# A change to a kernel

A Trainium2 kernel in Tile. Each change is traced through the code before it is run; then its result is given, and at the end why.

## The reference

~~~python
import jax, jax.numpy as jnp
from jax import lax
import numpy as np
D_MODEL = 1024
BATCH = 1
SEQ = 2048
DEPTH = 1
CONV_WIDTH = D_MODEL
CONV_KERNEL = 31
HEAD_DIM = 64
N_Q_HEADS = 16
N_KV_HEADS = 4
GROUP = N_Q_HEADS // N_KV_HEADS
ATTN_WIDTH = N_Q_HEADS * HEAD_DIM
KV_WIDTH = N_KV_HEADS * HEAD_DIM
WINDOW = 128
BLOCK = 128
ROPE_THETA = 10000.0
RMS_EPS = 1e-5
LN_EPS = 1e-5
N_BRANCHES = 2
SECTION_WIDTHS = (
    2 * CONV_WIDTH,
    CONV_WIDTH,
    ATTN_WIDTH,
    KV_WIDTH,
    KV_WIDTH,
    ATTN_WIDTH,
    N_BRANCHES * D_MODEL,
)
SPLIT_POINTS = tuple(int(v) for v in np.cumsum(SECTION_WIDTHS)[:-1])
IN_WIDTH = sum(SECTION_WIDTHS)
kernel_name = "hybrid_conformer_conv_swa_sink_gated_block"
def rmsnorm(x, g):
    xf = x.astype(jnp.float32)
    y = xf * lax.rsqrt(jnp.mean(xf * xf, axis=-1, keepdims=True) + RMS_EPS)
    return (y * g.astype(jnp.float32)).astype(x.dtype)
def layernorm(x, g, b):
    xf = x.astype(jnp.float32)
    mu = jnp.mean(xf, axis=-1, keepdims=True)
    var = jnp.mean(jnp.square(xf - mu), axis=-1, keepdims=True)
    y = (xf - mu) * lax.rsqrt(var + LN_EPS)
    return (y * g.astype(jnp.float32) + b.astype(jnp.float32)).astype(x.dtype)
def rope(t, pos):
    inv_freq = ROPE_THETA ** (-jnp.arange(0, HEAD_DIM, 2, dtype=jnp.float32) / HEAD_DIM)
    ang = pos.astype(jnp.float32)[:, None] * inv_freq[None, :]
    cos = jnp.cos(ang)[None, :, None, :]
    sin = jnp.sin(ang)[None, :, None, :]
    tf = t.astype(jnp.float32)
    t1, t2 = jnp.split(tf, 2, axis=-1)
    out = jnp.concatenate([t1 * cos - t2 * sin, t2 * cos + t1 * sin], axis=-1)
    return out.astype(t.dtype)
def conformer_conv(glu_in, w_dw, b_dw, ln_g, ln_b):
    a, b = jnp.split(glu_in, 2, axis=-1)
    h = a * jax.nn.sigmoid(b)
    h = lax.conv_general_dilated(
        h, w_dw[:, None, :].astype(h.dtype), window_strides=(1,),
        padding=[(CONV_KERNEL - 1, 0)],
        dimension_numbers=("NWC", "WIO", "NWC"),
        feature_group_count=CONV_WIDTH) + b_dw
    h = layernorm(h, ln_g, ln_b)
    return jax.nn.silu(h)
def sliding_window_attention(q, k, v, sinks):
    B, S = q.shape[0], q.shape[1]
    nb = S // BLOCK
    qb = q.reshape(B, nb, BLOCK, N_KV_HEADS, GROUP, HEAD_DIM)
    def band(t):
        tb = t.reshape(B, nb, BLOCK, N_KV_HEADS, HEAD_DIM)
        prev = jnp.pad(tb, ((0, 0), (1, 0), (0, 0), (0, 0), (0, 0)))[:, :-1]
        return jnp.concatenate([prev, tb], axis=2)
    kb, vb = band(k), band(v)
    scores = jnp.einsum("bnqhgd,bnkhd->bnhgqk", qb, kb).astype(jnp.float32) * (HEAD_DIM ** -0.5)
    qi = jnp.arange(BLOCK)[:, None]
    kj = jnp.arange(2 * BLOCK)[None, :]
    rel = qi + BLOCK - kj
    in_window = (rel >= 0) & (rel < WINDOW)
    key_pos = jnp.arange(nb)[:, None, None] * BLOCK - BLOCK + kj[None]
    mask = in_window[None] & (key_pos >= 0)
    scores = jnp.where(mask[None, :, None, None], scores, jnp.float32(-1e30))
    sink = sinks.astype(jnp.float32).reshape(N_KV_HEADS, GROUP)[None, None, :, :, None, None]
    m = jnp.maximum(jnp.max(scores, axis=-1, keepdims=True), sink)
    p = jnp.exp(scores - m)
    denom = jnp.sum(p, axis=-1, keepdims=True) + jnp.exp(sink - m)
    probs = (p / denom).astype(v.dtype)
    out = jnp.einsum("bnhgqk,bnkhd->bnqhgd", probs, vb)
    return out.reshape(B, S, ATTN_WIDTH)
def setup_inputs(seed: int = 0) -> dict:
    key = jax.random.key(seed)
    ks = jax.random.split(key, 13)
    f32 = jnp.float32
    x = jax.random.normal(ks[0], (BATCH, SEQ, D_MODEL), f32)
    norm_g = 1.0 + 0.02 * jax.random.normal(ks[1], (DEPTH, D_MODEL), f32)
    w_in = jax.random.normal(ks[2], (DEPTH, D_MODEL, IN_WIDTH), f32) * D_MODEL ** -0.5
    conv_dw_w = jax.random.normal(ks[3], (DEPTH, CONV_KERNEL, CONV_WIDTH), f32) * CONV_KERNEL ** -0.5
    conv_dw_b = 0.02 * jax.random.normal(ks[4], (DEPTH, CONV_WIDTH), f32)
    conv_ln_g = 1.0 + 0.02 * jax.random.normal(ks[5], (DEPTH, CONV_WIDTH), f32)
    conv_ln_b = 0.02 * jax.random.normal(ks[6], (DEPTH, CONV_WIDTH), f32)
    w_conv_out = jax.random.normal(ks[7], (DEPTH, CONV_WIDTH, D_MODEL), f32) * CONV_WIDTH ** -0.5
    attn_sinks = 0.5 * jax.random.normal(ks[8], (DEPTH, N_Q_HEADS), f32)
    w_attn_out = jax.random.normal(ks[9], (DEPTH, ATTN_WIDTH, D_MODEL), f32) * ATTN_WIDTH ** -0.5
    w_out = jax.random.normal(ks[10], (DEPTH, D_MODEL, D_MODEL), f32) * D_MODEL ** -0.5
    final_norm_g = 1.0 + 0.02 * jax.random.normal(ks[11], (D_MODEL,), f32)
    return {"x": x, "norm_g": norm_g, "w_in": w_in, "conv_dw_w": conv_dw_w,
            "conv_dw_b": conv_dw_b, "conv_ln_g": conv_ln_g, "conv_ln_b": conv_ln_b,
            "w_conv_out": w_conv_out, "attn_sinks": attn_sinks, "w_attn_out": w_attn_out,
            "w_out": w_out, "final_norm_g": final_norm_g}
def reference(x, norm_g, w_in, conv_dw_w, conv_dw_b, conv_ln_g, conv_ln_b,
              w_conv_out, attn_sinks, w_attn_out, w_out, final_norm_g):
    B, S = x.shape[0], x.shape[1]
    pos = jnp.arange(S, dtype=jnp.int32)
    for l in range(DEPTH):
        h = rmsnorm(x, norm_g[l])
        proj = jnp.einsum("bsd,de->bse", h, w_in[l])
        glu_in, conv_gate, q, k, v, attn_gate, merge_logits = jnp.split(proj, SPLIT_POINTS, axis=-1)
        c = conformer_conv(glu_in, conv_dw_w[l], conv_dw_b[l], conv_ln_g[l], conv_ln_b[l])
        y_conv = jnp.einsum("bsc,cd->bsd", c * jax.nn.silu(conv_gate), w_conv_out[l])
        q = rope(q.reshape(B, S, N_Q_HEADS, HEAD_DIM), pos)
        k = rope(k.reshape(B, S, N_KV_HEADS, HEAD_DIM), pos)
        v = v.reshape(B, S, N_KV_HEADS, HEAD_DIM)
        a = sliding_window_attention(q, k, v, attn_sinks[l])
        y_attn = jnp.einsum("bsa,ad->bsd", a * jax.nn.silu(attn_gate), w_attn_out[l])
        gates = jax.nn.sigmoid(merge_logits)
        g_conv, g_attn = jnp.split(gates, 2, axis=-1)
        merged = g_conv * y_conv + g_attn * y_attn
        x = x + jnp.einsum("bsd,de->bse", merged, w_out[l])
    return rmsnorm(x, final_norm_g)
_drawn_inputs = setup_inputs
def setup_inputs(seed=0):
    import zlib
    import numpy as np
    out = dict(_drawn_inputs(seed))
    spreads = {}
    factors = {'norm_g': 8.0,
     'conv_dw_b': 25.215,
     'conv_ln_g': 108.55,
     'conv_ln_b': 106.38,
     'attn_sinks': 200.0,
     'final_norm_g': 22.616}
    for name, (base, spread) in spreads.items():
        noise = np.random.default_rng([zlib.crc32(name.encode()), seed]).standard_normal(out[name].shape)
        drawn = base * np.exp(spread * noise) if base else spread * noise
        out[name] = __import__('jax').numpy.asarray(drawn.astype(out[name].dtype))
    for name, factor in factors.items():
        out[name] = (out[name] * factor).astype(out[name].dtype)
    return out
~~~

## The kernel

This version passes the check below.

~~~python
from collections import deque
from contextlib import ExitStack
from itertools import cycle
import numpy as np
import concourse.bass as bass
import concourse.tile as tile
from concourse import mybir
from concourse._compat import with_exitstack
from concourse.masks import make_identity
F32 = mybir.dt.float32
F32R = mybir.dt.float32r
I32 = mybir.dt.int32
AF = mybir.ActivationFunctionType
ALU = mybir.AluOpType
AX = mybir.AxisListType
P = 128
S = 2048
D = 1024
KC = D // P
T = 1024
NSWEEP = S // T
NB = T // P
TH = 512
TAPS = 31
HALO = TAPS - 1
HD = 64
NH = 16
NKV = 4
GQ = NH // NKV
C_GLU_A, C_GLU_B, C_CGATE, C_Q, C_K, C_V, C_AGATE, C_MC, C_MA = (
    0, 1024, 2048, 3072, 4096, 4352, 4608, 5632, 6656)
HH = HD // 2
E_Q, E_K = 3072 // P, 4096 // P
NR = TAPS + 4
EPS = 1e-5
NEG = -1e30
MM_US = 0.2275
LN_LAT = (9.0, 15.0)
LN_EVERY = 2.4
GLU_AFTER = (0, 4, 8, 12, 16, 20, 24, 28)
CONV_EVERY = 2.0
ATT_EVERY = 13.4
LAT = (16.0, 12.0)
SCALE = HD ** -0.5
@with_exitstack
def hybrid_block(ctx: ExitStack, tc: tile.TileContext, x, par_d, w_in, w_conv, sinks, w_attn, w_out,
                 fin_g, rope_t, out):
    nc = tc.nc
    pe, act, dve, pool = nc.tensor, nc.scalar, nc.vector, nc.gpsimd
    const = ctx.enter_context(tc.tile_pool(name="const", bufs=1))
    slots = ctx.enter_context(tc.tile_pool(name="slots", bufs=1))
    stage = ctx.enter_context(tc.tile_pool(name="stage", bufs=4))
    work = ctx.enter_context(tc.tile_pool(name="work", bufs=2))
    mm_ps = ctx.enter_context(tc.tile_pool(name="mm_ps", bufs=3, space=bass.MemoryType.PSUM))
    tp_ps = ctx.enter_context(tc.tile_pool(name="tp_ps", bufs=3, space=bass.MemoryType.PSUM))
    sc_ps = ctx.enter_context(tc.tile_pool(name="sc_ps", bufs=1, space=bass.MemoryType.PSUM))
    dram = ctx.enter_context(tc.tile_pool(name="dram", bufs=1, space=bass.MemoryType.DRAM))
    x2, out2 = x[0], out[0]
    wout = w_out[0].rearrange("(k p) e -> p k e", p=P)
    def f(ap):
        return ap.bitcast(F32)
    H = [f"h{i}" for i in range(16)]
    A = [f"a{i}" for i in range(16)]
    C = [f"c{i}" for i in range(8)]
    WIDE = set(C) | {"a14", "a15", "h14", "h15"}
    def slot(tag, shape, dt, name):
        n = int(np.prod(shape[1:]))
        full = HALO + T + 2 if tag in WIDE else 1024
        t = slots.tile([P, full], dt, tag=tag, name=name)
        v = t[:, 0:n]
        if len(shape) == 3:
            v = v.rearrange("p (a b) -> p a b", b=shape[2])
        elif len(shape) == 4:
            v = v.rearrange("p (a b c) -> p a b c", b=shape[2], c=shape[3])
        return v
    def t2k(name, dt=F32):
        return work.tile([P, TH], dt, tag="t2k", name=name, bufs=5)
    rot = {}
    def next_of(key, tags):
        rot.setdefault(key, cycle(range(len(tags))))
        return tags[next(rot[key])]
    def load_first(half):
        xs = []
        for j in range(4):
            r0 = (4 * half + j) * P
            xs.append(slot(A[7 * half + j], [P, D], F32, f"xf{half}_{j}"))
            nc.sync.dma_start(out=xs[-1], in_=x2[r0:r0 + P, :])
        return xs
    x_first = load_first(0)
    ident_r = const.tile([P, P], F32R, name="ident_r")
    ident = f(ident_r)
    ident_0 = slot(A[4], [P, P], F32, "ident_0")
    make_identity(nc, ident_0)
    dve.tensor_copy(out=ident_r, in_=ident_0)
    ones_0 = slot(A[5], [P, P], F32, "ones_0")
    dve.memset(ones_0, 1.0 / D)
    ones = const.tile([P, P], F32R, name="ones")
    dve.tensor_copy(out=ones, in_=ones_0)
    causal = const.tile([P, P], F32, name="causal")
    dve.memset(causal, 1.0)
    pool.affine_select(out=causal, in_=causal, pattern=[[-1, P]], compare_op=ALU.is_ge, fill=0.0,
                       base=0, channel_multiplier=1)
    causal_i = causal.bitcast(I32).unsqueeze(1).broadcast_to([P, GQ, P])
    eps = const.tile([P, 2], F32, name="eps_t")
    dve.memset(eps, EPS)
    act.activation(out=eps[:, 1:2], in_=eps[:, 0:1], func=AF.Sqrt)
    eps = eps[:, 0:1]
    sink_bc = const.tile([P, NH], F32, name="sink_bc")
    nsink = const.tile([P, NH], F32, name="nsink")
    nc.sync.dma_start(out=sink_bc, in_=sinks.partition_broadcast(P).rearrange("p o h -> p (o h)"))
    dve.tensor_scalar(out=nsink, in0=sink_bc, scalar1=-1.0, scalar2=None, op0=ALU.mult)
    par = const.tile([P, KC, NR], F32, name="par")
    nc.sync.dma_start(out=par, in_=par_d)
    def tap(c, j):
        return par[:, c, j:j + 1]
    g_norm = par[:, :, TAPS:TAPS + 1]
    def cbias(c):
        return par[:, c, TAPS + 1:TAPS + 2]
    def lng(c):
        return par[:, c, TAPS + 2:TAPS + 3]
    def lnb(c):
        return par[:, c, TAPS + 3:TAPS + 4]
    glu_halo = const.tile([P, KC, HALO], F32, name="glu_halo")
    dve.memset(glu_halo, 0.0)
    spill = {n: dram.tile([NSWEEP * KC, P, T], F32, name=f"d_{n}")
             for n in ("att", "ag", "cg", "ma", "mc")}
    d_q = dram.tile([2, 2, P, S // P, GQ, P], F32, name="d_q")
    d_k = dram.tile([2, 2, P, S], F32, name="d_k")
    v_halo = const.tile([P, NKV, 2, HD], F32R, name="v_halo")
    class Line:
        t = 0.0
        late = []
        bg = deque()
        soon = deque()
        bg_t = 0.0
        every = 2.0
        def spend(self, us):
            self.t += us
            if self.soon:
                self.soon.popleft()()
            while True:
                if self.bg and self.bg_t <= self.t:
                    self.bg.popleft()()
                    self.bg_t += self.every
                    continue
                if not self.bg:
                    self.bg_t = max(self.bg_t, self.t)
                due = sorted((c for c in self.late if c[0] <= self.t), key=lambda c: c[0])
                for c in due:
                    if c[2]():
                        self.late.remove(c)
                        self.step(c[1], c[2])
                        break
                else:
                    return
        def step(self, chain, ok):
            got = next(chain, None)
            if got is not None:
                self.t += got[0]
                self.late.append((self.t + got[1], chain, ok))
        def start(self, chain, ok=lambda: True):
            self.step(chain, ok)
        def after(self, us, chain):
            self.late.append((self.t + us, chain, lambda: True))
        def finish_bg(self):
            while self.bg:
                self.bg.popleft()()
        def finish(self):
            self.finish_bg()
            while self.late:
                self.t = max(self.t, min(c[0] for c in self.late))
                self.spend(0.1)
        def run(self, items):
            held = None
            for item in items:
                item[0]()
                if held is not None:
                    for us in held[1]():
                        self.spend(us)
                held = item
            for us in held[1]():
                self.spend(us)
            self.finish()
    line = Line()
    def split_lo(out_, full, hi, eng):
        eng.tensor_tensor(out=out_, in0=full, in1=f(hi), op=ALU.subtract)
    def load_w(src, name):
        parts = []
        for kh in range(2):
            raw = stage.tile([P, 4, P], F32, tag="raw", name=f"raw_{name}{kh}")
            nc.sync.dma_start(out=raw, in_=src[:, 4 * kh:4 * kh + 4, :])
            hi = stage.tile([P, 4, P], F32R, tag="whi", name=f"whi_{name}{kh}")
            lo = stage.tile([P, 4, P], F32R, tag="wlo", name=f"wlo_{name}{kh}")
            act.copy(hi, raw)
            split_lo(lo, raw, hi, pool)
            parts.append((hi, lo))
        return lambda k: (parts[k // 4][0][:, k % 4, :], parts[k // 4][1][:, k % 4, :])
    def project(src, rhs, name, evac, halves=(0, 1)):
        got = {}
        def prefetch():
            got["w"] = load_w(src, name)
        def blocks():
            for half in halves:
                ps = mm_ps.tile([P, TH], F32, tag="mm", name=f"mm_{name}{half}")
                for k in range(KC):
                    whi, wlo = got["w"](k)
                    r = rhs(k, half)
                    for i, (a, b) in enumerate(((whi, r[:, 0, :]), (whi, r[:, 1, :]), (wlo, r[:, 0, :]))):
                        pe.matmul(out=ps, lhsT=a, rhs=b, start=(k == 0 and i == 0),
                                  stop=(k == KC - 1 and i == 2))
                    if k == KC - 1:
                        evac(half, ps)
                    yield 3 * MM_US
        def by_halves():
            return [project(src, rhs, f"{name}{h}", evac, (h,)) for h in range(2)]
        return prefetch, blocks, by_halves
    def put_split(dst, src32, lo_eng):
        act.copy(dst[:, 0, :], src32)
        split_lo(dst[:, 1, :], src32, dst[:, 0, :], lo_eng)
    def make_tiles(tags, half, name):
        return [slot(tags[half * 8 + k], [P, 2, TH], F32R, f"{name}{half}_{k}") for k in range(KC)]
    raw_tags = cycle(("raw", "whi", "wlo"))
    def raw_tile(name):
        return stage.tile([P, TH], F32, tag=next(raw_tags), name=name)
    def build_h(s, b, tiles):
        r0 = s * T + b * P
        xt, ss = [], work.tile([P, 2], F32, tag="ss", name=f"ss{s}_{b}")
        for i in range(2):
            xh = raw_tile(f"x{s}_{b}_{i}")
            nc.sync.dma_start(out=xh, in_=x2[r0:r0 + P, i * TH:(i + 1) * TH])
            act.activation(out=t2k(f"sq{s}_{b}_{i}"), in_=xh, func=AF.Square,
                           accum_out=ss[:, i:i + 1])
            xt.append(xh)
        rs = work.tile([P, 2], F32, tag="rs", name=f"rs{s}_{b}")
        dve.tensor_tensor(out=rs[:, 0:1], in0=ss[:, 0:1], in1=ss[:, 1:2], op=ALU.add)
        act.activation(out=rs[:, 1:2], in_=rs[:, 0:1], func=AF.Sqrt, bias=eps, scale=1.0 / D)
        dve.reciprocal(out=rs[:, 0:1], in_=rs[:, 1:2])
        for i in range(2):
            dve.tensor_scalar(out=xt[i], in0=xt[i], scalar1=rs[:, 0:1], scalar2=None, op0=ALU.mult)
        yield 0.0, 8.0
        for i in range(2):
            tp = tp_ps.tile([P, 4, P], F32, tag="tp", name=f"tpx{s}_{b}_{i}")
            for j in range(4):
                pe.transpose(out=tp[:, j, :], in_=xt[i][:, j * P:(j + 1) * P], identity=ident)
            hs = t2k(f"hs{s}_{b}_{i}").rearrange("p (a b) -> p a b", b=P)
            dve.tensor_tensor(out=hs, in0=tp, in1=g_norm[:, 4 * i:4 * i + 4, :].broadcast_to([P, 4, P]),
                              op=ALU.mult)
            c0 = (b % 4) * P
            for j in range(4):
                dst = tiles[4 * i + j]
                act.copy(dst[:, 0, c0:c0 + P], hs[:, j, :])
                split_lo(dst[:, 1, c0:c0 + P], hs[:, j, :], dst[:, 0, c0:c0 + P], dve)
            yield 0.44, (1.0 if i == 0 else 0.0)
    h_tags = [H, H[8:16] + A[0:8]]
    a_tags = [A, H[0:8] + A[8:16]]
    ht = [make_tiles(h_tags[0], 0, "hT0_"), None]
    def build_h_first(half, xs):
        ss = work.tile([P, 2, 4], F32, tag="ss0", name=f"ssf{half}")
        for j in range(4):
            xt = xs[j]
            sq = slot(C[j], [P, D], F32, f"sqf{half}_{j}")
            act.activation(out=sq, in_=xt, func=AF.Square, accum_out=ss[:, 0, j:j + 1])
            act.activation(out=ss[:, 1, j:j + 1], in_=ss[:, 0, j:j + 1], func=AF.Sqrt, bias=eps,
                           scale=1.0 / D)
            dve.reciprocal(out=ss[:, 0, j:j + 1], in_=ss[:, 1, j:j + 1])
            dve.tensor_scalar(out=xt, in0=xt, scalar1=ss[:, 0, j:j + 1], scalar2=None, op0=ALU.mult)
        yield 0.0, 6.0
        if half == 1:
            ht[1] = make_tiles(h_tags[0], 1, "hT0_")
        for k in range(KC):
            tp = tp_ps.tile([P, 4, P], F32, tag="tp", name=f"tpf{half}_{k}")
            for j in range(4):
                pe.transpose(out=tp[:, j, :], in_=xs[j][:, k * P:(k + 1) * P], identity=ident)
            d = ht[half][k].rearrange("p a (j t) -> p a j t", t=P)
            act.activation(out=d[:, 0], in_=tp, func=AF.Copy, scale=g_norm[:, k, :])
            dve.scalar_tensor_tensor(out=d[:, 1], in0=tp, scalar=g_norm[:, k, :], in1=f(d[:, 0]),
                                     op0=ALU.mult, op1=ALU.subtract)
            yield 0.44, 0.8
    def program():
        for s in range(NSWEEP):
            yield from sweep(s)
    def sweep(s):
        AT, HT = a_tags[s], h_tags[s]
        hT = ht if s == 0 else list(ht)
        def h_rhs(k, half):
            return hT[half][k]
        glu_slot = [C[7], C[6], C[5], C[4], AT[14], AT[15], C[7], AT[14]]
        glu, cv, conv_done = {}, {}, []
        csum = work.tile([P, T], F32, tag="ln0", name=f"csum{s}", bufs=1)
        def conv_ops(c):
            ops = []
            def first():
                cv[c] = slot(C[c], [P, T], F32, f"cv{s}_{c}")
                dve.tensor_scalar(out=cv[c], in0=glu[c][:, 0:T], scalar1=tap(c, 0), scalar2=cbias(c),
                                  op0=ALU.mult, op1=ALU.add)
            def nxt(j):
                dve.scalar_tensor_tensor(out=cv[c], in0=glu[c][:, j:j + T], scalar=tap(c, j),
                                         in1=cv[c], op0=ALU.mult, op1=ALU.add)
                if j == TAPS - 1:
                    if not conv_done:
                        pool.tensor_copy(out=csum, in_=cv[c])
                    else:
                        pool.tensor_tensor(out=csum, in0=csum, in1=cv[c], op=ALU.add)
                    conv_done.append(c)
                    if len(conv_done) == KC:
                        line.start(ln_chain())
            ops.append(first)
            for j in range(1, TAPS):
                ops.append(lambda j=j: nxt(j))
            return ops
        def glu_items(c):
            def ev_b(half, ps):
                if half == 0:
                    glu[c] = slot(glu_slot[c], [P, HALO + T], F32, f"glu{s}_{c}")
                    pool.tensor_copy(out=glu[c][:, 0:HALO], in_=glu_halo[:, c, :])
                o = HALO + half * TH
                act.activation(out=glu[c][:, o:o + TH], in_=ps, func=AF.Sigmoid)
            def ev_a(half, ps):
                g = glu[c][:, HALO + half * TH:HALO + (half + 1) * TH]
                dve.tensor_tensor(out=g, in0=ps, in1=g, op=ALU.mult)
                if half == 1:
                    if s + 1 < NSWEEP:
                        pool.tensor_copy(out=glu_halo[:, c, :], in_=glu[c][:, T:T + HALO])
                    line.bg.extend(conv_ops(c))
            return [project(w_in[C_GLU_B // P + c], h_rhs, f"gb{s}_{c}", ev_b),
                    project(w_in[C_GLU_A // P + c], h_rhs, f"ga{s}_{c}", ev_a)]
        def gate_item(kind, col, func, e):
            def ev(half, ps):
                g = t2k(f"{kind}{s}_{e}_{half}")
                act.activation(out=g, in_=ps, func=func)
                nc.sync.dma_start(out=spill[kind][s * KC + e, :, half * TH:(half + 1) * TH], in_=g)
            return project(w_in[col // P + e], h_rhs, f"{kind}{s}_{e}", ev)
        def load_gate(kind, e, half):
            g = t2k(f"l{kind}{s}_{e}_{half}")
            nc.sync.dma_start(out=g, in_=spill[kind][s * KC + e, :, half * TH:(half + 1) * TH])
            return g
        cs = {}
        def load_rope():
            for half in range(2):
                cs[half] = slot(AT[11 + half], [P, 2, TH], F32, f"cs{s}_{half}")
                t0 = s * T + half * TH
                nc.sync.dma_start(out=cs[half], in_=rope_t[:, :, t0:t0 + TH])
        def rope_items(name, e, store):
            first = {}
            def ev_a(half, ps):
                t = first[half] = slot(AT[4 + half], [P, 2, TH], F32, f"ra{s}_{name}_{half}")
                dve.tensor_tensor(out=t[:, 0, :], in0=ps, in1=cs[half][:, 0, :], op=ALU.mult)
                dve.tensor_tensor(out=t[:, 1, :], in0=ps, in1=cs[half][:, 1, :], op=ALU.mult)
            def ev_b(half, ps):
                a = first[half]
                b = slot(AT[6], [P, 2, TH], F32, f"rb{s}_{name}_{half}")
                dve.tensor_tensor(out=b[:, 1, :], in0=ps, in1=cs[half][:, 1, :], op=ALU.mult)
                dve.tensor_tensor(out=b[:, 0, :], in0=ps, in1=cs[half][:, 0, :], op=ALU.mult)
                pool.tensor_tensor(out=a[:, 0, :], in0=a[:, 0, :], in1=b[:, 1, :], op=ALU.subtract)
                pool.tensor_tensor(out=a[:, 1, :], in0=a[:, 1, :], in1=b[:, 0, :], op=ALU.add)
                for i in range(2):
                    hl = slot(next_of("hl", AT[7:11]), [P, 2, TH], F32R, f"hl{s}_{name}_{half}_{i}")
                    put_split(hl, a[:, i, :], dve)
                    store(i, half, f(hl))
            return [project(w_in[e], h_rhs, f"{name}a{s}", ev_a),
                    project(w_in[e + 1], h_rhs, f"{name}b{s}", ev_b)]
        def store_k(i, half, hl):
            t0 = s * T + half * TH
            nc.sync.dma_start(out=d_k[:, i, :, t0:t0 + TH].rearrange("a p t -> p a t"), in_=hl)
        def store_q(r):
            def store(i, half, hl):
                b0 = s * NB + 4 * half
                for a in range(2):
                    nc.sync.dma_start(out=d_q[a, i, :, b0:b0 + 4, r, :],
                                      in_=hl[:, a, :].rearrange("p (b t) -> p b t", t=P))
            return store
        vt = {}
        def v_item(i):
            def chain(half, vs):
                yield 0.0, 7.0
                tp = tp_ps.tile([P, 4, P], F32, tag="tp", name=f"tpv{s}_{i}_{half}")
                for j in range(4):
                    pe.transpose(out=tp[:, j, :], in_=vs[:, j * P:(j + 1) * P], identity=ident)
                for j in range(2):
                    bp = 2 * half + j
                    if i == 0:
                        vt[bp] = slot(AT[bp], [P, 2, NKV, 2 * HD], F32R, f"vt{s}_{bp}")
                    src = tp[:, 2 * j:2 * j + 2, :].rearrange("p b (g d) -> p b g d", d=HD)
                    hi, lo = (vt[bp][:, :, 2 * i:2 * i + 2, a * HD:(a + 1) * HD] for a in range(2))
                    act.copy(hi, src)
                    split_lo(lo, src, hi, dve)
                yield 0.44, 0.0
            def ev(half, ps):
                vs = t2k(f"vs{s}_{i}_{half}")
                act.copy(vs, ps)
                line.start(chain(half, vs))
            return project(w_in[C_V // P + i], h_rhs, f"v{i}{s}", ev)
        def v_of(g, b):
            if b < 0:
                return v_halo[:, g]
            return vt[b // 2][:, b % 2, g, :]
        done, qk = {}, {}
        def load_qk(n):
            if n >= NKV * NB:
                return
            g, b = divmod(n, NB)
            blk = s * NB + b
            t = slot(next_of("qk", AT[11:14]), [P, 2, 4 * P], F32R, f"qk{s}_{n}")
            q, k = t[:, 0, :].rearrange("p (r t) -> p r t", t=P), t[:, 1, :].rearrange("p (a t) -> p a t", a=2)
            qk[n] = (q, k)
            fs = slice(g * HH, (g + 1) * HH)
            for i in range(4):
                nc.sync.dma_start(out=f(q[i * HH:(i + 1) * HH]), in_=d_q[i // 2, i % 2, fs, blk, :, :])
            k0 = max(blk - 1, 0) * P
            nk = (blk + 1) * P - k0
            for i in range(4):
                nc.sync.dma_start(out=f(k[i * HH:(i + 1) * HH, :, 2 * P - nk:]),
                                  in_=d_k[:, i % 2, fs, k0:k0 + nk].rearrange("a p t -> p a t"))
        def attention(n):
            g, b = divmod(n, NB)
            u = f"{s}_{g}_{b}"
            blk = s * NB + b
            first = blk == 0
            q, k = qk.pop(n)
            load_qk(n + 1)
            sc = sc_ps.tile([P, GQ, 2, P], F32, tag="sc", name=f"sc{u}")
            for h in range(GQ):
                for j in range(2):
                    if first:
                        o, r = sc[:, h, 1, :], k[:, j, P:]
                    else:
                        o, r = sc[:, h], k[:, j]
                    pe.matmul(out=o, lhsT=q[:, h, :], rhs=r, start=(j == 0), stop=(j == 1))
            ss = slot(next_of("ss", AT[4:7]), [P, 1024], F32, f"ss{u}")
            sb = ss[:, 0:512].rearrange("p (h q) -> p h q", q=P)
            oT = ss[:, 512:768].rearrange("p (a q) -> p a q", q=P)
            if first:
                pool.memset(sb, NEG)
            else:
                act.copy(sb, sc[:, :, 0, :])
            dve.copy_predicated(out=sb, mask=causal_i, data=sc[:, :, 1, :])
            st = work.tile([P, 6, GQ], F32, tag="st", name=f"st{u}", bufs=3)
            mx, ngm, es, den, rinv, dlt = (st[:, i, :] for i in range(6))
            hd = slice(g * GQ, (g + 1) * GQ)
            dve.tensor_reduce(out=mx, in_=sb, axis=AX.X, op=ALU.max, negate=True)
            dve.scalar_tensor_tensor(out=ngm, in0=mx, scalar=SCALE, in1=nsink[:, hd], op0=ALU.mult,
                                     op1=ALU.min)
            dve.tensor_tensor(out=dlt, in0=sink_bc[:, hd], in1=ngm, op=ALU.add)
            act.activation(out=es, in_=dlt, func=AF.Exp)
            for h in range(GQ):
                act.activation(out=sb[:, h, :], in_=sb[:, h, :], func=AF.Exp, scale=SCALE,
                               bias=ngm[:, h:h + 1], accum_out=den[:, h:h + 1])
            dve.tensor_tensor(out=den, in0=den, in1=es, op=ALU.add)
            dve.reciprocal(out=rinv, in_=den)
            pool.tensor_tensor(out=sb, in0=sb, in1=rinv.unsqueeze(2).broadcast_to([P, GQ, P]), op=ALU.mult)
            yield 0.96, LAT[0]
            tpp = tp_ps.tile([P, GQ, P], F32, tag="tp", name=f"tpp{u}")
            for h in range(GQ):
                pe.transpose(out=tpp[:, h, :], in_=sb[:, h, :], identity=ident)
            pt = slot(next_of("pt", AT[7:9]), [P, 2, GQ, P], F32R, f"pt{u}")
            act.copy(pt[:, 0], tpp)
            split_lo(pt[:, 1], tpp, pt[:, 0], dve)
            if first:
                seq = [(v_of(g, b), pt)]
            else:
                pc = slot(next_of("pc", AT[9:11]), [P, 2, GQ, P], F32R, f"pc{u}")
                for i in range(2):
                    pool.affine_select(out=pc[:, i], in_=f(pt[:, i]), pattern=[[0, GQ], [1, P]],
                                       compare_op=ALU.is_ge, fill=0.0, base=0, channel_multiplier=-1)
                    pool.affine_select(out=pt[:, i], in_=f(pt[:, i]), pattern=[[0, GQ], [-1, P]],
                                       compare_op=ALU.is_gt, fill=0.0, base=0, channel_multiplier=1)
                seq = [(v_of(g, b), pc), (v_of(g, b - 1), pt)]
            yield 0.44, LAT[1]
            ov = tp_ps.tile([P, GQ, P], F32, tag="tp", name=f"ov{u}")
            nm = 2 * len(seq)
            for i in range(nm):
                vv, pp = seq[i // 2]
                pe.matmul(out=ov, lhsT=vv, rhs=pp[:, i % 2], start=(i == 0), stop=(i == nm - 1))
            ovp = ov.rearrange("p (i r) q -> p i r q", r=2)
            for r, own, other in ((0, slice(0, HD), slice(HD, P)), (1, slice(HD, P), slice(0, HD))):
                act.copy(oT[own], ovp[other, :, r, :])
                dve.tensor_tensor(out=oT[own], in0=ovp[own, :, r, :], in1=oT[own], op=ALU.add)
            nc.sync.dma_start(
                out=spill["att"][s * KC + 2 * g:s * KC + 2 * g + 2, :, b * P:(b + 1) * P].rearrange(
                    "c p q -> p c q"),
                in_=oT)
            done[n] = True
            if n == NKV * NB - 1 and s + 1 < NSWEEP:
                pool.tensor_copy(out=v_halo, in_=f(vt[NB // 2 - 1][:, 1]).rearrange(
                    "p g (a d) -> p g a d", d=HD))
            yield nm * MM_US, 0.0
        def start_attention():
            load_qk(0)
            for n in range(NKV * NB):
                line.after(8.0 + n * ATT_EVERY, attention(n))
        ln = {}
        def ln_parts(src, name):
            parts = []
            for half in range(2):
                full = src[:, half * TH:(half + 1) * TH]
                hi, lo = (t2k(f"{name}{p}{s}_{half}", F32R) for p in "hl")
                act.copy(hi, full)
                split_lo(lo, full, hi, dve)
                parts.append((hi, lo))
            return parts
        def ln_stats(parts, name):
            st = sc_ps.tile([P, T], F32, tag="sc", name=f"{name}{s}")
            for half in range(2):
                for i in range(2):
                    pe.matmul(out=st[:, half * TH:(half + 1) * TH], lhsT=ones, rhs=parts[half][i],
                              start=(i == 0), stop=(i == 1))
            return st
        def ln_center(c):
            dve.tensor_tensor(out=cv[c], in0=cv[c], in1=ln["mu"], op=ALU.subtract)
            if c == 0:
                ln["v"] = work.tile([P, T], F32, tag="ln0", name=f"vsum{s}", bufs=1)
            for half in range(2):
                hs = slice(half * TH, (half + 1) * TH)
                if c == 0:
                    act.activation(out=ln["v"][:, hs], in_=cv[c][:, hs], func=AF.Square)
                else:
                    q = t2k(f"sq{s}_{c}_{half}")
                    act.activation(out=q, in_=cv[c][:, hs], func=AF.Square)
                    dve.tensor_tensor(out=ln["v"][:, hs], in0=ln["v"][:, hs], in1=q, op=ALU.add)
        def ln_recip(i):
            r = ln["r"][:, i * (T // 4):(i + 1) * (T // 4)]
            dve.reciprocal(out=r, in_=r)
        def ln_apply(c):
            dve.tensor_tensor(out=cv[c], in0=cv[c], in1=ln["r"], op=ALU.mult)
            act.activation(out=cv[c], in_=cv[c], func=AF.Silu, scale=lng(c), bias=lnb(c))
        def ln_chain():
            parts = ln_parts(csum, "csum")
            yield 0.0, LN_LAT[0]
            st = ln_stats(parts, "lnmu")
            ln["mu"] = slot(AT[15], [P, T], F32, f"mu{s}")
            act.copy(ln["mu"], st)
            line.every = LN_EVERY
            line.bg.extend([lambda c=c: ln_center(c) for c in range(KC)])
            line.bg.append(lambda: line.start(ln_chain2()))
            yield 4 * MM_US, 0.0
        def ln_chain2():
            parts = ln_parts(ln["v"], "vsum")
            yield 0.0, LN_LAT[1]
            st = ln_stats(parts, "lnvar")
            ln["r"] = slot(AT[14], [P, T], F32, f"rstd{s}")
            act.activation(out=ln["r"], in_=st, func=AF.Sqrt, bias=eps)
            work_ops = [lambda i=i: ln_recip(i) for i in range(4)]
            work_ops += [lambda c=c: ln_apply(c) for c in range(KC)]
            work_ops.append(lambda: ln.update(done=True))
            line.bg.extendleft(reversed(work_ops))
            yield 4 * MM_US, 0.0
        gates = [gate_item("ag", C_AGATE, AF.Silu, e) for e in range(KC)]
        gates += [gate_item("cg", C_CGATE, AF.Silu, e) for e in range(KC)]
        gates += [gate_item("ma", C_MA, AF.Sigmoid, e) for e in range(KC)]
        gates += [gate_item("mc", C_MC, AF.Sigmoid, e) for e in range(KC)]
        line.every = CONV_EVERY
        others = rope_items("k", E_K, store_k) + [v_item(i) for i in range(2)]
        for r in range(GQ):
            others += rope_items(f"q{r}_", E_Q + 2 * r, store_q(r))
        nqkv = len(others)
        others += gates
        glu_after = list(GLU_AFTER)
        load_rope()
        if s == 0:
            halves = [item[2]() for item in glu_items(0) + others[:1]]
            halves[0][0][0]()
            xs = load_first(1)
            for _ in build_h_first(0, x_first):
                pass
            line.start(build_h_first(1, xs))
            for half in range(2):
                for i, item in enumerate(halves):
                    yield ((lambda: None) if half == i == 0 else item[half][0],) + item[half][1:]
            glu_after.pop(0)
        for i, item in enumerate(others):
            if glu_after and i == glu_after[0]:
                glu_after.pop(0)
                items = glu_items(KC - 1 - len(glu_after))
                yield from items
            if s or i:
                yield item
            if i == nqkv:
                start_attention()
        aT, uT = [[None] * KC, [None] * KC], []
        def gated(dst, kind, e, half, other):
            g = load_gate(kind, e, half)
            dve.tensor_tensor(out=g, in0=g, in1=other(), op=ALU.mult)
            put_split(dst, g, dve)
        def a_op(e, h):
            aT[h][e] = slot(AT[8 * h + e], [P, 2, TH], F32R, f"aT{s}_{h}_{e}")
            gated(aT[h][e], "ag", e, h, lambda: load_gate("att", e, h))
        a_ops = [lambda e=e, h=h: a_op(e, h) for h in range(2) for e in range(KC)]
        u_ops = [lambda e=e, h=h: gated(uT[h][e], "cg", e, h, lambda: cv[e][:, h * TH:(h + 1) * TH])
                 for e in range(KC) for h in range(2)]
        def tail_chain(ops):
            line.bg.extend(ops)
            return
            yield
        def start_tail():
            line.late.append((line.t, tail_chain(a_ops[:14]), lambda: NKV * NB - 1 in done))
            line.late.append((line.t, tail_chain(a_ops[14:]), lambda: "done" in ln))
        def start_u():
            uT.extend(make_tiles(HT, h, f"uT{s}_") for h in range(2))
            line.bg.extend(u_ops)
        mp = {}
        def ya_item(e, first):
            def ev(half, ps):
                if half == 0:
                    mp[e] = slot(C[e], [P, T], F32, f"mp{s}_{e}")
                g = load_gate("ma", e, half)
                dve.tensor_tensor(out=mp[e][:, half * TH:(half + 1) * TH], in0=ps, in1=g, op=ALU.mult)
            prefetch, blocks, _ = project(w_attn[e], lambda k, half: aT[half][k],
                                       f"ya{s}_{e}", ev)
            if not first:
                return prefetch, blocks
            def first_blocks():
                line.finish()
                start_u()
                yield from blocks()
            return prefetch, first_blocks
        mT = []
        def yc_item(e):
            def ev(half, ps):
                if not mT:
                    mT.extend(make_tiles(AT, h, f"mT{s}_") for h in range(2))
                g = load_gate("mc", e, half)
                dve.tensor_tensor(out=g, in0=ps, in1=g, op=ALU.mult)
                pool.tensor_tensor(out=g, in0=g, in1=mp[e][:, half * TH:(half + 1) * TH], op=ALU.add)
                put_split(mT[half][e], g, dve)
            return project(w_conv[e], lambda k, half: uT[half][k], f"yc{s}_{e}", ev)
        start_tail()
        yield ya_item(0, True)
        for e in range(1, KC):
            yield ya_item(e, False)
        for e in range(KC):
            yield yc_item(e)
        gb = work.tile([P, D], F32, tag="ln0", name=f"gb{s}", bufs=1)
        nc.sync.dma_start(out=gb, in_=fin_g.partition_broadcast(P))
        y, yss = {}, {}
        nxt_h = s + 1 < NSWEEP
        if nxt_h:
            ht[:] = [make_tiles(h_tags[s + 1], 0, f"hT{s + 1}_"), None]
        wo = {}
        def load_wo(n, k):
            raw = raw_tile(f"rawo{s}_{n}_{k}")
            nc.sync.dma_start(out=raw, in_=wout[:, k, n * TH:(n + 1) * TH])
            w = slot(C[k], [P, 2, TH], F32R, f"wo{s}_{n}_{k}")
            act.copy(w[:, 0, :], raw)
            split_lo(w[:, 1, :], raw, w[:, 0, :], dve)
            wo[(n, k)] = w
        def finish_block(n, b, ps):
            r0 = s * T + b * P
            ns = slice(n * TH, (n + 1) * TH)
            dve.tensor_tensor(out=y[b][:, ns], in0=ps, in1=y[b][:, ns], op=ALU.add)
            act.activation(out=t2k(f"ysq{s}_{n}_{b}"), in_=y[b][:, ns], func=AF.Square,
                           accum_out=yss[b][:, n:n + 1])
            if n == 0:
                return
            rs = work.tile([P, 2], F32, tag="rs", name=f"yrs{s}_{b}")
            dve.tensor_tensor(out=rs[:, 0:1], in0=yss[b][:, 0:1], in1=yss[b][:, 1:2], op=ALU.add)
            act.activation(out=rs[:, 1:2], in_=rs[:, 0:1], func=AF.Sqrt, bias=eps, scale=1.0 / D)
            dve.reciprocal(out=rs[:, 0:1], in_=rs[:, 1:2])
            parts = 2 if s == NSWEEP - 1 and b == NB - 1 else 1
            for i in range(parts):
                cols = slice(i * D // parts, (i + 1) * D // parts)
                dve.scalar_tensor_tensor(out=y[b][:, cols], in0=y[b][:, cols], scalar=rs[:, 0:1],
                                         in1=gb[:, cols], op0=ALU.mult, op1=ALU.mult)
                nc.sync.dma_start(out=out2[r0:r0 + P, cols], in_=y[b][:, cols])
        def out_item(n, b):
            r0 = s * T + b * P
            def prefetch():
                if n == 0:
                    y[b] = slot(HT[b], [P, T], F32, f"y{s}_{b}")
                    nc.sync.dma_start(out=y[b], in_=x2[r0:r0 + P, :])
                    yss[b] = work.tile([P, 2], F32, tag="yss", name=f"yss{s}_{b}", bufs=NB)
            def blocks():
                ps = mm_ps.tile([P, TH], F32, tag="mm", name=f"o{s}_{n}_{b}")
                c0 = (b % 4) * P
                for k in range(KC):
                    m, w = mT[b // 4][k], wo[(n, k)]
                    for i, (a, r) in enumerate(((m[:, 0], w[:, 0]), (m[:, 0], w[:, 1]), (m[:, 1], w[:, 0]))):
                        pe.matmul(out=ps, lhsT=a[:, c0:c0 + P], rhs=r, start=(k == 0 and i == 0),
                                  stop=(k == KC - 1 and i == 2))
                    if n == 0 and b == NB - 1:
                        load_wo(1, k)
                    if k == KC - 1:
                        finish_block(n, b, ps)
                    yield 3 * MM_US
                if nxt_h:
                    if n == 0 and b % 2 == 1:
                        line.start(build_h(s + 1, b // 2, ht[0]))
                    if n == 1 and 3 <= b < 7:
                        if b == 3:
                            ht[1] = make_tiles(h_tags[s + 1], 1, f"hT{s + 1}_")
                        line.start(build_h(s + 1, b + 1, ht[1]))
            return prefetch, blocks
        line.soon.extend([lambda k=k: load_wo(0, k) for k in range(KC)])
        for n in range(2):
            for b in range(NB):
                yield out_item(n, b)
    line.run(program())
def tiles_of(w, cols):
    return np.ascontiguousarray(w[:, cols].reshape(KC, P, -1, P).transpose(2, 1, 0, 3))
def columns():
    cols = np.arange(7680)
    half = np.arange(HH)
    q = [C_Q + (g * GQ + r) * HD + i * HH + half for r in range(GQ) for i in range(2) for g in range(NKV)]
    k = [C_K + g * HD + i * HH + half for i in range(2) for g in range(NKV)]
    cols[C_Q:C_K], cols[C_K:C_V] = np.concatenate(q), np.concatenate(k)
    return cols
def rope_tables():
    inv = (10000.0 ** (-np.arange(0, HD, 2, dtype=np.float32) / np.float32(HD)).astype(np.float64))
    inv = inv.astype(np.float32)
    ang = (np.arange(S, dtype=np.float32)[:, None] * inv[None, :]).astype(np.float32)
    c = np.cos(ang.astype(np.float64)).astype(np.float32)
    n = np.sin(ang.astype(np.float64)).astype(np.float32)
    return np.ascontiguousarray(np.tile(np.stack([c.T, n.T], 1), (NKV, 1, 1)))
def kernel(**inputs):
    import concourse.bacc as _bacc
    from concourse.bass_utils import run_bass_kernel_spmd as _run
    nc = _bacc.Bacc("TRN2", target_bir_lowering=False, num_devices=1)
    a = {n: np.asarray(v) for n, v in inputs.items()}
    rows = np.concatenate([a["conv_dw_w"][0], a["norm_g"], a["conv_dw_b"], a["conv_ln_g"], a["conv_ln_b"]])
    allc = np.arange(D)
    given = [
        ("x", a["x"]),
        ("par", rows.reshape(NR, KC, P).transpose(2, 1, 0)),
        ("w_in", tiles_of(a["w_in"][0], columns())),
        ("w_conv_out", tiles_of(a["w_conv_out"][0], allc)),
        ("attn_sinks", a["attn_sinks"]),
        ("w_attn_out", tiles_of(a["w_attn_out"][0], allc)),
        ("w_out", a["w_out"]),
        ("final_norm_g", a["final_norm_g"]),
        ("rope", rope_tables()),
    ]
    arrays, args = {}, []
    for name, a in given:
        a = np.ascontiguousarray(a)
        arrays[f"in_{name}_dram"] = a
        args.append(nc.dram_tensor(f"in_{name}_dram", a.shape, F32, kind="ExternalInput").ap())
    args.append(nc.dram_tensor("out_0_dram", (1, S, D), F32, kind="ExternalOutput").ap())
    with tile.TileContext(nc) as tc:
        with tc.manual_schedule(engines={nc.tensor.engine}):
            hybrid_block(tc, *args)
    r = _run(nc, [arrays], core_ids=[0])
    return r.results[0]["out_0_dram"]
~~~

## The check

Each version is built for the chip and then run in the instruction-level simulator with its race detector on. The run must end, and the outputs must be finite and agree with the reference within bounds. A version can fail by a data race, a semaphore race, a deadlock, NaN or inf, wrong values, a read of memory that it has not written, or a refusal by the build. The simulator fills memory that was never written with NaN and refuses most reads of bytes that still belong to an earlier tile. Tile gives a tile its slot at its first write; tiles of one tag take their slots in the order in which the code first writes them, while other ready work may be reordered; a deadlock over slots is found when the kernel is built.

## Change 1, to the kernel above

~~~diff
--- before.py
+++ after.py
@@ -35,12 +35,12 @@
 EPS = 1e-5
 NEG = -1e30
 MM_US = 0.2275
-LN_LAT = (9.0, 15.0)
+LN_LAT = (14.0, 30.0)
 LN_EVERY = 2.4
 GLU_AFTER = (0, 4, 8, 12, 16, 20, 24, 28)
-CONV_EVERY = 2.0
-ATT_EVERY = 13.4
-LAT = (16.0, 12.0)
+CONV_EVERY = 2.4
+ATT_EVERY = 14.5
+LAT = (22.0, 14.0)
 SCALE = HD ** -0.5
 @with_exitstack
 def hybrid_block(ctx: ExitStack, tc: tile.TileContext, x, par_d, w_in, w_conv, sinks, w_attn, w_out,
@@ -400,7 +400,7 @@
                 return
             g, b = divmod(n, NB)
             blk = s * NB + b
-            t = slot(next_of("qk", AT[11:14]), [P, 2, 4 * P], F32R, f"qk{s}_{n}")
+            t = slot(next_of("qk", AT[11:13]), [P, 2, 4 * P], F32R, f"qk{s}_{n}")
             q, k = t[:, 0, :].rearrange("p (r t) -> p r t", t=P), t[:, 1, :].rearrange("p (a t) -> p a t", a=2)
             qk[n] = (q, k)
             fs = slice(g * HH, (g + 1) * HH)
@@ -426,7 +426,7 @@
                     else:
                         o, r = sc[:, h], k[:, j]
                     pe.matmul(out=o, lhsT=q[:, h, :], rhs=r, start=(j == 0), stop=(j == 1))
-            ss = slot(next_of("ss", AT[4:7]), [P, 1024], F32, f"ss{u}")
+            ss = slot(next_of("ss", AT[4:7] + AT[13:14]), [P, 1024], F32, f"ss{u}")
             sb = ss[:, 0:512].rearrange("p (h q) -> p h q", q=P)
             oT = ss[:, 512:768].rearrange("p (a q) -> p a q", q=P)
             if first:
@@ -434,7 +434,7 @@
             else:
                 act.copy(sb, sc[:, :, 0, :])
             dve.copy_predicated(out=sb, mask=causal_i, data=sc[:, :, 1, :])
-            st = work.tile([P, 6, GQ], F32, tag="st", name=f"st{u}", bufs=3)
+            st = work.tile([P, 6, GQ], F32, tag="st", name=f"st{u}", bufs=4)
             mx, ngm, es, den, rinv, dlt = (st[:, i, :] for i in range(6))
             hd = slice(g * GQ, (g + 1) * GQ)
             dve.tensor_reduce(out=mx, in_=sb, axis=AX.X, op=ALU.max, negate=True)
@@ -447,7 +447,8 @@
                                bias=ngm[:, h:h + 1], accum_out=den[:, h:h + 1])
             dve.tensor_tensor(out=den, in0=den, in1=es, op=ALU.add)
             dve.reciprocal(out=rinv, in_=den)
-            pool.tensor_tensor(out=sb, in0=sb, in1=rinv.unsqueeze(2).broadcast_to([P, GQ, P]), op=ALU.mult)
+            for h in range(GQ):
+                act.activation(out=sb[:, h, :], in_=sb[:, h, :], func=AF.Copy, scale=rinv[:, h:h + 1])
             yield 0.96, LAT[0]
             tpp = tp_ps.tile([P, GQ, P], F32, tag="tp", name=f"tpp{u}")
             for h in range(GQ):
@@ -459,11 +460,10 @@
                 seq = [(v_of(g, b), pt)]
             else:
                 pc = slot(next_of("pc", AT[9:11]), [P, 2, GQ, P], F32R, f"pc{u}")
-                for i in range(2):
-                    pool.affine_select(out=pc[:, i], in_=f(pt[:, i]), pattern=[[0, GQ], [1, P]],
-                                       compare_op=ALU.is_ge, fill=0.0, base=0, channel_multiplier=-1)
-                    pool.affine_select(out=pt[:, i], in_=f(pt[:, i]), pattern=[[0, GQ], [-1, P]],
-                                       compare_op=ALU.is_gt, fill=0.0, base=0, channel_multiplier=1)
+                pool.affine_select(out=pc, in_=f(pt), pattern=[[0, 2], [0, GQ], [1, P]],
+                                   compare_op=ALU.is_ge, fill=0.0, base=0, channel_multiplier=-1)
+                pool.affine_select(out=pt, in_=f(pt), pattern=[[0, 2], [0, GQ], [-1, P]],
+                                   compare_op=ALU.is_gt, fill=0.0, base=0, channel_multiplier=1)
                 seq = [(v_of(g, b), pc), (v_of(g, b - 1), pt)]
             yield 0.44, LAT[1]
             ov = tp_ps.tile([P, GQ, P], F32, tag="tp", name=f"ov{u}")
@@ -487,7 +487,7 @@
         def start_attention():
             load_qk(0)
             for n in range(NKV * NB):
-                line.after(8.0 + n * ATT_EVERY, attention(n))
+                line.after(22.0 + n * ATT_EVERY, attention(n))
         ln = {}
         def ln_parts(src, name):
             parts = []
@@ -499,11 +499,11 @@
                 parts.append((hi, lo))
             return parts
         def ln_stats(parts, name):
-            st = sc_ps.tile([P, T], F32, tag="sc", name=f"{name}{s}")
+            st = []
             for half in range(2):
+                st.append(mm_ps.tile([P, TH], F32, tag="mm", name=f"{name}{s}_{half}"))
                 for i in range(2):
-                    pe.matmul(out=st[:, half * TH:(half + 1) * TH], lhsT=ones, rhs=parts[half][i],
-                              start=(i == 0), stop=(i == 1))
+                    pe.matmul(out=st[half], lhsT=ones, rhs=parts[half][i], start=(i == 0), stop=(i == 1))
             return st
         def ln_center(c):
             dve.tensor_tensor(out=cv[c], in0=cv[c], in1=ln["mu"], op=ALU.subtract)
@@ -528,7 +528,8 @@
             yield 0.0, LN_LAT[0]
             st = ln_stats(parts, "lnmu")
             ln["mu"] = slot(AT[15], [P, T], F32, f"mu{s}")
-            act.copy(ln["mu"], st)
+            for half in range(2):
+                act.copy(ln["mu"][:, half * TH:(half + 1) * TH], st[half])
             line.every = LN_EVERY
             line.bg.extend([lambda c=c: ln_center(c) for c in range(KC)])
             line.bg.append(lambda: line.start(ln_chain2()))
@@ -538,7 +539,8 @@
             yield 0.0, LN_LAT[1]
             st = ln_stats(parts, "lnvar")
             ln["r"] = slot(AT[14], [P, T], F32, f"rstd{s}")
-            act.activation(out=ln["r"], in_=st, func=AF.Sqrt, bias=eps)
+            for half in range(2):
+                act.activation(out=ln["r"][:, half * TH:(half + 1) * TH], in_=st[half], func=AF.Sqrt, bias=eps)
             work_ops = [lambda i=i: ln_recip(i) for i in range(4)]
             work_ops += [lambda c=c: ln_apply(c) for c in range(KC)]
             work_ops.append(lambda: ln.update(done=True))
@@ -549,6 +551,11 @@
         gates += [gate_item("ma", C_MA, AF.Sigmoid, e) for e in range(KC)]
         gates += [gate_item("mc", C_MC, AF.Sigmoid, e) for e in range(KC)]
         line.every = CONV_EVERY
+        def ahead(item, work):
+            def blocks():
+                work()
+                yield from item[1]()
+            return item[0], blocks
         others = rope_items("k", E_K, store_k) + [v_item(i) for i in range(2)]
         for r in range(GQ):
             others += rope_items(f"q{r}_", E_Q + 2 * r, store_q(r))
@@ -568,14 +575,13 @@
                     yield ((lambda: None) if half == i == 0 else item[half][0],) + item[half][1:]
             glu_after.pop(0)
         for i, item in enumerate(others):
+            todo = [item] if s or i else []
             if glu_after and i == glu_after[0]:
                 glu_after.pop(0)
-                items = glu_items(KC - 1 - len(glu_after))
-                yield from items
-            if s or i:
-                yield item
+                todo = glu_items(KC - 1 - len(glu_after)) + todo
             if i == nqkv:
-                start_attention()
+                todo[0] = ahead(todo[0], start_attention)
+            yield from todo
         aT, uT = [[None] * KC, [None] * KC], []
         def gated(dst, kind, e, half, other):
             g = load_gate(kind, e, half)
~~~

### Trace

1. The diff, hunk by hunk.
 - Pacing constants: `LN_LAT` becomes (14, 30), `CONV_EVERY` 2.4, `ATT_EVERY` 14.5, `LAT` (22, 14). They set the emission order, and PE is scheduled manually.
 - `qk` rotates over AT[11:13], two tags. `ss` rotates over AT[4:7] + AT[13:14], four tags. `st` has 4 bufs.
 - Softmax normalisation moves from one Pool multiply to four ACT copies.
 - Four `affine_select` calls become two over [P,2,GQ,P].
 - Attention offset goes from 8 to 22.
 - `ln_stats` uses two `mm` tiles (one bank each) instead of one `sc` tile. Its two readers are split by half.
 - `ahead` and `todo` move `start_attention` into the blocks of the first item at i == 12.

2. Control flow. For s=0, i=0, `todo` is empty and i is not 12, so nothing is indexed. `nqkv` = 2+2+8 = 12, and 12 is in `GLU_AFTER`. There `todo` is [gb3, ga3, ag0] and `todo[0]` becomes a 2-tuple. `run` uses only `item[0]` and `item[1]`. `by_halves` is used only on `glu_items(0) + others[:1]`, never on a wrapped item. Closed.

3. Does `load_qk(0)` come before the q and k stores? `run` calls gb3's prefetch, then item 11's blocks, and gb3's blocks only one item later. Item 11 is the last rope item, so every `store_q` and `store_k` is already emitted. It also emits the last read of `cs` (AT[11], AT[12]), so the `qk` tiles follow in code order. The `vt` tiles come from items 2 and 3, with a 7 us delay, long before. Closed.

4. Two `qk` slots. `attention(n)` pops tile n, then calls `load_qk(n + 1)`, which takes the slot of n-1. The last readers of n-1 are its score matmuls, emitted in the first step of attention(n-1). Trip 0 fills AT[11], n=1 AT[12], n=2 AT[11] again; n=31 loads nothing. The `rot` counters are created once over lengths 2 and 4 and keep those lengths in sweep 1. Closed.

5. Four `ss` slots against chain length. A chain lives about 0.96+22+0.44+14 = 37.4 us before its last step. Chain n+4 starts 58 us after chain n, so n's `oT` reads are emitted first. `pt` and `pc` have two tags: step 2 of n+2 comes about 29+23 = 52 us after n's start, step 3 of n at 37. All `st` uses lie in the first step. AT[13] holds 1024 floats per partition and `ss` needs 1024. Its next tile is an `aT` tile, released only after `NKV * NB - 1 in done`. Closed.

6. `act.activation(... func=AF.Copy, scale=rinv[:, h:h + 1])`: a [P,1] scale operand in SBUF, which the Trainium skill allows for ACTIVATE. `rinv` is written by `dve.reciprocal` just before, and Tile orders the cross-engine read. In place over one [P,128] row per head, element for element. Values match the old product.

7. `affine_select`. `pc` and `f(pt)` are [P,2,GQ,P], and the pattern counts 2, 4, 128 match. A leading step of 0 gives both halves the mask of the old loop. With the partition dim the operand is 4-D, which fits the 4-D tensor layout. The `pc` read of `pt` is coded before the in-place write, and Tile tracks the WAR. Both operands are SBUF on Pool. Closed.

8. PSUM: 3 `mm` + 3 `tp` + one 4 KiB `sc` (two banks) = 8 banks, unchanged. Each half has its own bank, so each start flag touches only its own group. Could the two `mm` tiles starve an open projection? At most one `ps` is open at a yield, so 1+2 = 3 slots. The two other slots belong to tiles whose evacuations are already emitted. The writes into `ln["mu"]` (AT[15], former `glu[5]`) and `ln["r"]` (AT[14], former `glu[7]`) need the convolution reads, which csum already follows, and in sweep 0 also the Pool copies into `glu_halo`, emitted before those reads. The next projection can then obtain a slot. Closed.

9. Conv slots at 2.4 us. Each channel takes 31 × 2.4 = 74.4 us. In sweep 0 conv 0 runs from about 30 to 104, before `glu[6]` reuses C[7] near 440. Conv 4 ends near 402, before `glu[7]` takes AT[14] near 510. cv[4] to cv[7] reuse C tags after the conv that read them. Closed.

10. The t2k suspicion. `ln_parts` holds 4 of 5 `t2k` tiles until `ln_stats`, now 30 us later. A `gated` call needs two (`g` and the `att` load). If an `a_op` were emitted inside that window with gates still to come, its second tile would wait for the LN matmuls, later gate tiles would queue behind it, `mm` would fill, and PE could not reach those matmuls. Do the windows meet?
 - Sweep 0: conv ends near 30+595 = 625, mean statistics near 639, centring about 19 us more, chain 2 from 659 to 689.
 - Attention starts near 18 × 10.92 = 197, about 200 with the transposes. Its last chain starts at 200+22+31 × 14.5 = 671 and ends near 709.
 - `a_ops[:14]` wait for attention 31, hence about 709, some 20 us after the hold ends.

11. Sweep 1: conv from about 22 to 617, chain 2 about 651 to 681, attention end about 705. Could conv stall and slip? Six items take 65.5/(1−2.31/14.5) = 78 us, so channels 4 to 7 are ready near 296, 374, 452, 530. They are wanted near 320, 394, 468, 543. No stall, so the margin stays near 24 us. During the hold only gates take `t2k`, one at a time, each freed by its DMA. One free slot serves them.

12. Space: slots 28 × 4096 + 12 × 4224 = 165376; stage 24576; `t2k` 10240; `ln0` 4096; const about 5800; `st` now 384; other small work tiles about 450. The sum is about 210920 bytes against about 208 KiB. The growth is 96 bytes, so it fits.

13. Tail. PE work to the end of the gates is about 60 × 10.92 + 74 + 10 = 739 us, past the attention end; `line.finish()` drains the rest before `start_u`. No fault remains. The riskiest access is the pair of `mm` tiles with `t2k` held for 30 us. It closes on the gate `lambda: NKV * NB - 1 in done`, reached about 20 us after the hold ends. The forecast is a pass.

Verdict before the run: it passes the check (chance of passing: 83 in 100).

### Result

The version passed the check. It also gave the right result on a Trainium2 chip.

## Why change 1 passed

A near version produced NaN or inf:

~~~text
NonfiniteError: d_q_118 has 4096 nan elements, 25%
~~~

From that version to this one:

~~~diff
--- before.py
+++ after.py
@@ -552,4 +552,9 @@
         gates += [gate_item("mc", C_MC, AF.Sigmoid, e) for e in range(KC)]
         line.every = CONV_EVERY
+        def ahead(item, work):
+            def blocks():
+                work()
+                yield from item[1]()
+            return item[0], blocks
         others = rope_items("k", E_K, store_k) + [v_item(i) for i in range(2)]
         for r in range(GQ):
@@ -571,12 +576,11 @@
             glu_after.pop(0)
         for i, item in enumerate(others):
-            if i == nqkv:
-                start_attention()
+            todo = [item] if s or i else []
             if glu_after and i == glu_after[0]:
                 glu_after.pop(0)
-                items = glu_items(KC - 1 - len(glu_after))
-                yield from items
-            if s or i:
-                yield item
+                todo = glu_items(KC - 1 - len(glu_after)) + todo
+            if i == nqkv:
+                todo[0] = ahead(todo[0], start_attention)
+            yield from todo
         aT, uT = [[None] * KC, [None] * KC], []
         def gated(dst, kind, e, half, other):
~~~

The fragile place is the first `load_qk(0)`, which reads `d_q` rows that the last rope item stores. `run` calls an item's prefetch, then the blocks of the held item, so generator code before a `yield` runs while the preceding item's blocks are still pending.

In the near version `if i == nqkv: start_attention()` stands before any yield at i = 12. Item 11, the second `q3_` projection, is then held, and `store_q(3)` is not yet emitted. Each query load reads `d_q[i // 2, i % 2, fs, blk, :, :]`, 32 × 4 × 128 = 16384 elements. The missing r = 3 is one quarter, 4096 elements, which matches the message's 4096 and 25%. The message does not name the DMA; one of these four loads is the likely reader.

The rule comes from the code: a read emitted ahead of its write has no write to depend on. Here `todo[0] = ahead(todo[0], start_attention)` moves the call into gb3's blocks, which `run` starts only after item 11's blocks. The original kernel was protected by calling `start_attention()` after `yield from items` and `yield item`. The near version on a chip was not run.

The trace in hindsight. The forecast was right. Step 3 decided it: gb3's prefetch, then item 11's blocks, and gb3's blocks one item later, so every `store_q` precedes `load_qk(0)`. No step's conclusion is false, but step 10 times `a_ops[:14]` too early: `start_tail()` stands after the loop over `others`, so they enter `line.late` only when the last gate item is held, by the same count near 59 × 10.92 + 74 + 10 = 728 and not 709, which widens the margin. Recounted: 12 items before the gates, 18 × 10.92 = 197, hold end 689 against attention end 709, 60 × 10.92 + 74 + 10 = 739, and 210920 bytes of about 208 KiB. The pass settles the `t2k` hold, the `mm` slots and the space. The times in steps 9 to 11 are paced estimates from `line`, not run. Step 13 ranks the `t2k` hold as riskiest; the near version's failure was in step 3's place.

To carry over. When a call that emits loads is moved within a generator whose consumer runs each item's blocks one item late, check which item is still held at that point and whether its stores feed those loads.
